# A change to a kernel

A Trainium2 kernel in raw Bass. Each change is traced through the code before it is run; then its result is given, and at the end why.

## The inputs

From the reference program:

~~~python
D_MODEL = 1024
BATCH = 1
SEQ = 1024
DEPTH = 1
N_META = 16
HEAD_DIM = 64
ATTN_HEADS = 8
ATTN_WIDTH = ATTN_HEADS * HEAD_DIM
CONV_WIDTH = D_MODEL - ATTN_WIDTH
CONV_GROUPS = CONV_WIDTH // HEAD_DIM
CONV_K = 3
BLOCK_Q = 128
N_EXPERT_GROUPS = 4
EXPERTS_PER_GROUP = 8
N_EXPERTS = N_EXPERT_GROUPS * EXPERTS_PER_GROUP
TOP_K = 2
D_EXPERT = 512
EXPERT_BLOCK = 128
EPS = 1e-6
MASK_VALUE = -1e30
SPLIT_SIZES = (ATTN_WIDTH, ATTN_WIDTH, ATTN_WIDTH, ATTN_HEADS, CONV_WIDTH, CONV_WIDTH, CONV_WIDTH)
PROJ_COLS = sum(SPLIT_SIZES)
SPLIT_POINTS = tuple(int(p) for p in np.cumsum(SPLIT_SIZES)[:-1])
kernel_name = "hymba_fox_shortconv_hiermoe_block"
_drawn_inputs = setup_inputs
def setup_inputs(seed: int = 0) -> dict:
    key = jax.random.key(seed)
    ks = jax.random.split(key, 20)
    def nrm(k, shape, scale):
        return jax.random.normal(k, shape, jnp.float32) * scale
    return {
        "x": nrm(ks[0], (BATCH, SEQ, D_MODEL), 1.0),
        "meta_tokens": nrm(ks[1], (N_META, D_MODEL), 1.0),
        "norm_mix_g": 1.0 + nrm(ks[2], (DEPTH, D_MODEL), 0.02),
        "w_in": nrm(ks[3], (DEPTH, D_MODEL, PROJ_COLS), D_MODEL ** -0.5),
        "b_forget": jax.random.uniform(ks[4], (DEPTH, ATTN_HEADS), jnp.float32, 1.0, 5.0),
        "q_norm_g": 1.0 + nrm(ks[5], (DEPTH, HEAD_DIM), 0.02),
        "k_norm_g": 1.0 + nrm(ks[6], (DEPTH, HEAD_DIM), 0.02),
        "conv_w": nrm(ks[7], (DEPTH, CONV_K, CONV_WIDTH), CONV_K ** -0.5),
        "attn_out_g": 1.0 + nrm(ks[8], (DEPTH, ATTN_WIDTH), 0.02),
        "conv_out_g": 1.0 + nrm(ks[9], (DEPTH, CONV_WIDTH), 0.02),
        "w_out": nrm(ks[10], (DEPTH, D_MODEL, D_MODEL), D_MODEL ** -0.5),
        "norm_ffn_g": 1.0 + nrm(ks[11], (DEPTH, D_MODEL), 0.02),
        "w_router_group": nrm(ks[12], (DEPTH, D_MODEL, N_EXPERT_GROUPS), D_MODEL ** -0.5),
        "b_router_group": nrm(ks[13], (DEPTH, N_EXPERT_GROUPS), 0.01),
        "w_router_expert": nrm(ks[14], (DEPTH, D_MODEL, N_EXPERTS), D_MODEL ** -0.5),
        "b_router_expert": nrm(ks[15], (DEPTH, N_EXPERTS), 0.01),
        "w_gate": nrm(ks[16], (DEPTH, N_EXPERTS, D_MODEL, D_EXPERT), D_MODEL ** -0.5),
        "w_up": nrm(ks[17], (DEPTH, N_EXPERTS, D_MODEL, D_EXPERT), D_MODEL ** -0.5),
        "w_down": nrm(ks[18], (DEPTH, N_EXPERTS, D_EXPERT, D_MODEL), D_EXPERT ** -0.5),
    }
def setup_inputs(seed=0):
    import zlib
    import numpy as np
    out = dict(_drawn_inputs(seed))
    spreads = {}
    factors = {'q_norm_g': 3.452,
     'k_norm_g': 3.147,
     'attn_out_g': 3.227,
     'conv_out_g': 3.105,
     'norm_ffn_g': 2.898,
     'b_router_group': 6.689,
     'b_router_expert': 5.342}
    for name, (base, spread) in spreads.items():
        noise = np.random.default_rng([zlib.crc32(name.encode()), seed]).standard_normal(out[name].shape)
        drawn = base * np.exp(spread * noise) if base else spread * noise
        out[name] = __import__('jax').numpy.asarray(drawn.astype(out[name].dtype))
    for name, factor in factors.items():
        out[name] = (out[name] * factor).astype(out[name].dtype)
    return out
~~~

## The kernel

This version passes the check below. Parts that the changes do not touch are left out, as marked.

~~~python
import concourse.bass as bass
from concourse import mybir
from contextlib import ExitStack
F32 = mybir.dt.float32
# ... lines 5 to 10 stand in the diff
P = 128
D = 1024
KT = D // P
T = 1024
NT = T // P
META = 16
KEYS = T + META
KPAD = KEYS + META
H = 8
HD = 64
AW = H * HD
CW = D - AW
CT = CW // P
AUG = HD + 2
NG = 4
NE = 32
EG = NE // NG
F = 512
FT = F // P
EPS = 1e-6
NEG = -1e30
MAX_OVER = 2 * T // P - 1
COLS = NE + MAX_OVER + 3
# ... lines 34 to 38 left out
BASE = 16512
class Plan:
    def __init__(self, nc, at, end):
        self.nc, self.at, self.end = nc, at, end
    def __call__(self, name, shape, dt=F32):
        n = 1
        for s in shape[1:]:
            n *= s
        size = n * (2 if dt == BF16 else 4)
        t = self.nc.alloc_sbuf_tensor_at(name, list(shape), dt, offset=self.at)
        self.at += -(-size // 32) * 32
        assert self.at <= self.end, (name, self.at, self.end)
        return t
# ... lines 52 to 84 left out
def groups(i):
    blocks = list(range(i + 2))
# ... lines 87 to 96 left out
def build(nc, x, meta, g_mix, w_in, b_forget, gq, gk, conv_w, g_attn, g_conv, w_out, g_ffn,
          w_rg, b_rg, w_re, b_re, w_gate, w_up, w_down, out):
    ctx = ExitStack()
    with ctx:
        def sem(name):
            return ctx.enter_context(nc.semaphore(name))
        top = BASE + 212800
        small = Plan(nc, BASE, BASE + 20000)
        ident = small("ident", [P, P])
# ... lines 106 to 118 left out
        gconvT = small("gconvT", [P, CT])
        convwT = small("convwT", [P, 3, CT])
        bf_b = small("bf_b", [P, H])
        gqk_b = small("gqk_b", [P, 2, HD])
        br_c = small("br_c", [NG + NE, 1])
        stat = small("stat", [P, 2, H])
        ms = small("ms", [P, 4])
        negmax = small("negmax", [P, 2])
        rowsum = small("rowsum", [P, 2, H])
        lT = small("lT", [P, T])
        logits = small("logits", [P, NT, NG + NE])
        tokcode = small("tokcode", [P, NT])
        gates = small("gates", [P, 2, NT])
        eps_b = small("eps_b", [P, 1])
        one_b = small("one_b", [P, 1])
# ... lines 134 to 140 stand in the diff
        p = Plan(nc, A0, top)
        uT = p("uT", [P, KT, KEYS])
        ring_at = p.at
        win = p("win", [P, 3, KT, AW + H])
        conv = p("conv", [P, CT, T])
        v_at = p.at
        v = p("v", [P, NT + 1, AW])
        qT_at = p.at
        qT = p("qT", [P, H, T])
        kT = p("kT", [P, H, KPAD])
        kn_at = p.at
        c_ = Plan(nc, qT_at, kn_at)
        xin = c_("xin", [P, 2, D])
        hn = c_("hn", [P, 2, D])
        sqj = c_("sqj", [P, D])
# ... lines 156 to 193 left out
        oc = Plan(nc, ring_at, v_at)
        rowhot = oc("rowhot", [P, 2 * NT, P])
        colhot = oc("colhot", [P, 2 * NT, COLS])
        over = oc("over", [P, 2, NE])
        nover = oc("nover", [P, NE])
        cnt = oc("cnt", [P, NE])
        bcmp = oc("bcmp", [P, MAX_OVER + 3, NE])
        r8 = [oc(f"r8_{n}", [P, 2, NT]) for n in range(10)]
        r4 = [oc(f"r4_{n}", [P, NT, NG]) for n in range(2)]
        tabf = [oc(f"tabf_{n}", [P, COLS]) for n in range(3)]
        iotag = oc("iotag", [P, NG])
        w_ = Plan(nc, v_at, top)
# ... lines 206 to 224 stand in the diff
        ONE_BANK = NH - H - 1
        def pt_bank(n, no):
            return 6 if no % 2 == 0 or n >= ONE_BANK else 2
        big = ps[:, :, :].rearrange("p b n -> p (b n)")
        def buf(job, width, rows=P):
            at = 3 * 512 * side(job)
            return big[0:rows, at:at + width]
        dram_u2 = nc.dram_tensor("u2_rows", [T, D], F32).ap()
        dram_h1 = nc.dram_tensor("h1_rows", [T, D], F32).ap()
        ys = nc.dram_tensor("expert_rows", [2 * T, D], F32).ap()
# ... lines 235 to 270 left out
        rows_out = sem("u2_rows_out")
        h1_out = sem("h1_rows_out")
        gexp_ready = sem("gexp_ready")
        route_ready = sem("route_ready")
        gate_ask = sem("gate_ask")
        gate_exp = sem("gate_exp")
# ... lines 277 to 303 stand in the diff
            eng.wait_ge(used[side(job)], uses(job))
        toks = [NT] + list(range(NT))
        def rows(t):
# ... lines 307 to 312 stand in the diff
        def width(i):
            return KPAD if i == NT - 1 else META + P * (i + 1)
        def banks(i):
            return -(-width(i) // 512)
# ... lines 317 to 323 left out
        def _(sp):
            w_in_k = w_in.rearrange("(k p) c -> p k c", p=P)
            def load_x(n):
                t = toks[n]
                if n >= 2:
                    sp.wait_ge(hn_ready, n - 1)
                src = meta[:, :] if t == NT else x[P * t:P * (t + 1), :]
                sp.dma_start(xin[0:rows(t), n % 2, :], src).then_inc(x_in[n % 2], 16)
            def load_chunk(u):
                s = u % 3
                if u >= 3:
                    wait_made(sp, ("B", u - 3))
# ... lines 336 to 339 left out
                else:
                    col = (COL_V, AW, 0)[u - CT]
                    n = AW + H if col == COL_V else AW
                    sp.dma_start(win[:, s, :, 0:n], w_in_k[:, :, col:col + n]).then_inc(win_in[s], 16)
# ... lines 344 to 355 left out
            wait_made(sp, ("Q", NT - 1))
            sp.dma_start(wo[:, :, :], w_out.rearrange("(k p) c -> p k c", p=P)).then_inc(wo_in, 16)
            sp.dma_start(gffn_b[:, :], g_ffn.partition_broadcast(P)).then_inc(wo_in, 16)
            for i in range(NT):
                if i:
                    wait_used(sp, ("W", i - 1))
                sp.dma_start(xr[:, :], x[P * i:P * (i + 1), :]).then_inc(xr_in, 16)
            sp.wait_ge(pv_done, NH)
            def load_expert(e, s):
                sp.dma_start(wg[:, s, :, :], w_gate[e].rearrange("(k p) f -> p k f", p=P)).then_inc(wg_in[s], 16)
                sp.dma_start(wu[:, s, :, :], w_up[e].rearrange("(k p) f -> p k f", p=P)).then_inc(wu_in[s], 16)
                sp.dma_start(wd[:, s, :, :], w_down[e].rearrange("(k p) f -> p k f", p=P)).then_inc(wd_in[s], 16)
            load_expert(0, 0)
# ... lines 369 to 395 stand in the diff
            def then(ins):
                count[0] += 1
                ins.then_inc(pool_step, 1)
                pool.wait_ge(pool_step, count[0])
            for tile_, value in ((ident, 0.0), (identb, 0.0), (maskb, 0.0), (tri, 1.0), (tris, 1.0),
                                 (ones, 1.0), (sel, 0.0), (eps_b, EPS), (one_b, 1.0), (blockones, 0.0), (lf, 0.0), (fz, 0.0), (kn, 1.0), (qn, 1.0)):
                then(nc.gpsimd.memset(tile_[:], value))
            for tile_, op, fill in ((ident, ALU.not_equal, 1.0), (identb, ALU.not_equal, 1.0)):
# ... lines 404 to 434 left out
            pool.wait_ge(conv_done, CT)
            nc.gpsimd.memset(kT[:, :, KEYS:], 0.0).then_inc(consts, 1)
            for i in range(NT):
                wait_used(pool, ("W", i))
# ... lines 439 to 449 stand in the diff
                pool.wait_ge(idx_ready, s + 1)
                nc.gpsimd.indirect_dma_start(
                    out=xg[:, s, :], out_offset=None, in_=dram_u2[:, :],
# ... lines 453 to 484 stand in the diff
        def _(pe):
            mm = nc.tensor.matmul
            def start(job):
                if uses(job) > 1:
                    pe.wait_ge(used[side(job)], uses(job) - 1)
            def done(job, last):
                last.then_inc(made[side(job)], 1)
            def turn_x(t, n):
# ... lines 493 to 496 left out
                for k in range(KT):
                    last = nc.tensor.transpose(buf(job, KT * P)[:, P * k:P * k + r],
                                               hn[0:r, n % 2, P * k:P * (k + 1)], ident[0:r, 0:r])
# ... lines 500 to 503 left out
            def channels(kind, c):
# ... lines 505 to 507 left out
                n_chunk, size, at = (2, 512, META) if kind == "B" else (3, (T + 2) // 3, META - 2)
                for j in range(n_chunk):
                    for k in range(KT):
                        last = mm(ps[:, 3 * side(job) + j, 0:size], win[:, c % 3, k, P * sect:P * (sect + 1)],
                                  uT[:, k, at + size * j:at + size * (j + 1)], start=(k == 0), stop=(k == KT - 1))
                done(job, last)
            def conv_mean(c):
# ... lines 515 to 517 left out
                for j in range(2):
                    last = mm(ps[:, 3 * side(job) + j, :], blockones[:, :], ysq[:, 512 * j:512 * (j + 1)],
                              start=True, stop=True)
                done(job, last)
            def tokens(job, slot, n_chunk, size):
# ... lines 523 to 525 left out
                for j in range(n_chunk):
                    for k in range(KT):
                        last = mm(ps[0:rows(t), 3 * side(job) + j, 0:size], uT[:, k, a:b],
                                  win[:, slot, k, size * j:size * (j + 1)], start=(k == 0), stop=(k == KT - 1))
                done(job, last)
            def turn_heads(job, n):
# ... lines 532 to 534 left out
                src, at = (kn, toks.index(t)) if kind == "KT" else (qn, t)
                r = rows(t)
                for h in range(H):
                    last = nc.tensor.transpose(buf(job, H * P)[0:AUG, P * h:P * h + r], src[0:r, at % 2, h, :],
                                               ident[0:r, 0:r])
                done(job, last)
            def scores(n):
# ... lines 542 to 546 left out
                size = width(i) // banks(i)
# ... lines 548 to 550 left out
                at = META + P * i - size * b
                done(job, mm(ps[:, b0 + b, at:size], identb[:, :], maskb[:, 0:size - at], start=False, stop=True))
            def turn(n, g):
# ... lines 554 to 560 left out
                for m, j in enumerate(groups(heads[n][0])[g]):
                    at = max(0, META + P * (j - 1))
                    last = nc.tensor.transpose(ps[:, pt_bank(n, no), P * m:P * (m + 1)],
                                               probs[:, n % 2, at:at + P], ident[:, :])
                last.then_inc(pt_made, 1)
            def times_v(n, part, parts):
# ... lines 567 to 570 left out
                blocks = [(g, j) for g, js in enumerate(gs) for j in js]
                for g, j in blocks[len(blocks) * part // parts:len(blocks) * (part + 1) // parts]:
# ... lines 573 to 577 left out
                    last = mm(ps[a:a + HD, OB, P * (h // 2):P * (h // 2 + 1)], v[0:r, t, HD * h:HD * (h + 1)],
                              pT[0:r, n % 2, P * j:P * (j + 1)], start=(j == 0), stop=(j == i + 1))
                    if j == i + 1:
                        last.then_inc(pv_done, 1)
            def extra(kind, i):
# ... lines 583 to 585 left out
                if kind == "N":
                    pe.wait_ge(l2_ready, i + 1)
                    last = nc.tensor.transpose(ps[0:H, b0, 0:P], l2[:, :], ident[:, :])
                elif kind == "M":
# ... lines 590 to 592 left out
                    for c in range(CT):
                        last = mm(ps[:, b0, P * c:P * (c + 1)], sel[:, c, :], l2T[:, :], start=False,
                                  stop=(c == CT - 1))
                elif kind == "W":
# ... lines 597 to 600 left out
                    for j in range(2):
                        for k in range(KT):
                            lhs = aT[:, k, :] if k < CT else conv[:, k - CT, P * i:P * (i + 1)]
                            last = mm(ps[:, b0 + j, :], lhs, wo[:, k, 512 * j:512 * (j + 1)],
                                      start=(k == 0), stop=(k == KT - 1))
                elif kind == "U":
                    pe.wait_ge(u2_ready, i + 1)
                    for k in range(KT):
                        last = nc.tensor.transpose(buf(job, D)[:, P * k:P * (k + 1)], u2[:, P * k:P * (k + 1)],
                                                   ident[:, :])
                else:
                    wait_used(pe, ("U", i))
                    for k in range(KT):
                        last = mm(ps[0:NG + NE, b0, 0:P], wr[:, k, :], u2T[:, k, :], start=(k == 0),
# ... lines 615 to 652 left out
            wait_used(pe, ("KT", NT - 1))
# ... lines 654 to 677 left out
            for t in range(NT):
                last = nc.tensor.transpose(ps[:, 3 * side(job), (NG + NE) * t:(NG + NE) * (t + 1)],
                                           lT[0:NG + NE, P * t:P * (t + 1)], ident[0:NG + NE, 0:NG + NE])
            done(job, last)
# ... lines 682 to 685 left out
            mm(ps[:, b0, 0:NT * NE], tris[:, :], both[:, :, :].rearrange("p t e -> p (t e)"), start=True, stop=False)
            mm(ps[:, b0, 0:NT * NE], ones[:, :], prev[:, 0:NT, :].rearrange("p t e -> p (t e)"),
               start=False, stop=True)
            done(job, mm(ps[:, b0, NT * NE:(NT + 1) * NE], ones[:, :], prev[:, NT, :], start=True, stop=True))
            job = ("TABLE", 0)
            start(job)
            pe.wait_ge(gate_ask, 3)
            for m in range(2 * NT):
                last = mm(ps[:, 3 * side(job), 0:COLS], rowhot[:, m, :], colhot[:, m, :],
# ... lines 695 to 731 stand in the diff
            A = nc.scalar.activation
            def then(ins):
                count[0] += 1
                ins.then_inc(act_step, 1)
                act.wait_ge(act_step, count[0])
            def inv_root(dst, src, scale):
                then(A(dst, src, ACT.Ln, bias=eps_b[0:dst.shape[0], :], scale=scale))
                return A(dst, dst, ACT.Exp, scale=-0.5)
            nc.scalar.preload_act_table_set("natural_log_exp_and_others")
            act.wait_ge(consts, 1)
            for n, t in enumerate(toks):
# ... lines 743 to 747 left out
                inv_root(ms[0:r, n % 2:n % 2 + 1], ms[0:r, n % 2:n % 2 + 1], 1.0 / D).then_inc(rs_ready, 1)
            def conv_root(c):
# ... lines 750 to 753 left out
                A(rsb[:, :], buf(("R", c), T), ACT.Ln, bias=eps_b[:, :]).then_inc(used[side(("R", c))], 1)
                wait_used(act, ("R", c))
                count[0] -= 1
                A(rsb[:, :], rsb[:, :], ACT.Exp, scale=-0.5).then_inc(rsb_ready, 1)
            for c in range(CT):
# ... lines 759 to 763 left out
                A(csb[:, :].rearrange("p (j n) -> p j n", j=3), ps[:, b0:b0 + 3, 0:(T + 2) // 3],
                  ACT.Copy).then_inc(used[side(job)], 1)
# ... lines 766 to 769 left out
                A(ysq[:, :], conv[:, c, :], ACT.Square).then_inc(ysq_ready, 1)
            for n, t in enumerate(toks):
# ... lines 772 to 776 left out
                A(fz[0:r, t, :], ps[0:r, b0 + 1, AW - VC:VC], ACT.Copy).then_inc(used[side(job)], 1)
# ... lines 778 to 781 left out
            A(fe[:, :, :], fe[:, :, :], ACT.Ln, bias=one_b[:, :]).then_inc(fe_ready, 1)
            n = 0
            for job in JOBS:
                kind, t = job[0], job[1]
                if kind in ("K", "Q"):
# ... lines 787 to 790 left out
                    A(sq[0:r, :], ps[0:r, 3 * side(job), :], ACT.Square).then_inc(sq_ready, 1)
# ... lines 792 to 794 left out
                elif kind in ("KT", "QT"):
# ... lines 796 to 799 left out
                    dst = kT[0:AUG, :, slice(*u_cols(t))] if kind == "KT" else qT[0:AUG, :, P * t:P * (t + 1)]
                    A(dst, buf(job, H * P)[0:AUG, :].rearrange("p (h n) -> p h n", h=H)[:, :, 0:r],
                      ACT.Copy).then_inc(used[side(job)], 1)
            def evict(n):
                for g, js in enumerate(groups(heads[n][0])):
                    no = group_no(n, g)
                    if no % 2:
# ... lines 807 to 809 left out
                        A(pT[:, n % 2, P * js[0]:P * (js[-1] + 1)], ps[:, pt_bank(n, no), 0:P * len(js)],
                          ACT.Copy).then_inc(pt_out[1], 1)
            def extra(kind, i):
                if kind == "ASQ":
# ... lines 814 to 816 left out
                    A(asq[:, :], ot[:, :], ACT.Square).then_inc(asq_ready, 1)
                elif kind == "ARS":
# ... lines 819 to 822 left out
                    A(rsa[:, :], ps[:, 3 * side(job), :], ACT.Ln).then_inc(used[side(job)], 1)
                    wait_used(act, job)
                    A(rsa[:, :], rsa[:, :], ACT.Exp, scale=-0.5).then_inc(rsa_ready, 1)
                elif kind == "URS":
                    wait_used(act, ("W", i))
                    then(A(u2sq[:, :], h1b[:, :], ACT.Square, accum_out=ms[:, 2:3]))
                    inv_root(ms[:, 2:3], ms[:, 2:3], 1.0 / D).then_inc(u2rs_ready, 1)
                else:
# ... lines 831 to 834 left out
                    A(u2T[:, :, :].rearrange("p k n -> p (k n)"), buf(job, D), ACT.Copy).then_inc(used[side(job)], 1)
            extras = {1: "ASQ", 3: "ARS", 5: "URS", 6: "U"}
            for n, (i, h) in enumerate(heads):
# ... lines 838 to 840 left out
                if n >= 2:
                    last = len(groups(heads[n - 2][0])) - 1
                    act.wait_ge(pt_made, group_no(n - 2, last) + 1)
                job = ("S", i, h)
                A(probs[:, n % 2, 0:width(i)].rearrange("p (b n) -> p b n", b=banks(i)),
# ... lines 846 to 849 left out
            evict(NH - 1)
            for kind in ("ASQ", "ARS", "URS", "U"):
                extra(kind, NT - 1)
            act.wait_ge(gate_ask, 1)
# ... lines 854 to 877 stand in the diff
            V = nc.vector
            def then(ins):
                count[0] += 1
                ins.then_inc(dve_step, 1)
                dve.wait_ge(dve_step, count[0])
# ... lines 883 to 887 left out
            def take_turned(t):
# ... lines 889 to 891 left out
                V.tensor_tensor(uT[:, :, a:b], buf(job, KT * P).rearrange("p (k n) -> p k n", k=KT)[:, :, 0:r],
                                bc(gmixT[:, :], [P, KT, r]), ALU.mult).then_inc(used[side(job)], 1)
            for n, t in enumerate(toks):
# ... lines 895 to 898 left out
                V.tensor_scalar(hn[0:r, n % 2, :], xin[0:r, n % 2, :], ms[0:r, n % 2:n % 2 + 1], None,
                                ALU.mult).then_inc(hn_ready, 1)
# ... lines 901 to 905 left out
            def conv_norm(c):
                dve.wait_ge(rsb_ready, c + 1)
                V.scalar_tensor_tensor(conv[:, c, :], conv[:, c, :], gconvT[:, c:c + 1], rsb[:, :],
                                       ALU.mult, ALU.mult).then_inc(conv_done, 1)
            for c in range(CT):
# ... lines 911 to 914 left out
                V.tensor_tensor(uc[:, :].rearrange("p (j n) -> p j n", j=3), ps[:, b0:b0 + 3, 0:(T + 2) // 3],
                                csb[:, :].rearrange("p (j n) -> p j n", j=3), ALU.mult).then_inc(used[side(job)], 1)
# ... lines 917 to 923 left out
                V.tensor_tensor(y, y, buf(job, T), ALU.mult).then_inc(used[side(job)], 1)
# ... lines 925 to 931 left out
            V.scalar_tensor_tensor(fe[:, :, :], fz[:, :, :], -1.0, fz[:, :, :], ALU.mult, ALU.max).then_inc(f_ready, 1)
# ... lines 933 to 951 left out
            for kind, t in [j for j in JOBS if j[0] in ("K", "Q")]:
# ... lines 953 to 956 left out
                V.tensor_reduce(stat[0:r, n % 2, :], sq[0:r, :].rearrange("p (h d) -> p h d", h=H), AX.X,
                                ALU.add).then_inc(ss_ready, 1)
                at = toks.index(t) if kind == "K" else t
                dst = (kn if kind == "K" else qn)[0:r, at % 2, :, :]
                if at >= 2:
                    wait_made(dve, ("KT", toks[at - 2]) if kind == "K" else ("QT", at - 2))
# ... lines 963 to 967 left out
                src = ps[0:r, 3 * side(job), :].rearrange("p (h d) -> p h d", h=H)
                V.tensor_tensor(dst[:, :, 0:HD], src, bc(stat[0:r, n % 2, :], [r, H, HD]),
                                ALU.mult).then_inc(used[side(job)], 1)
                wait_used(dve, job)
                if kind == "Q":
                    V.tensor_tensor(dst[:, :, 0:HD], dst[:, :, 0:HD],
                                    gqk_b[:, 0, :].unsqueeze(1).broadcast_to([P, H, HD]),
                                    ALU.mult).then_inc(kn_ready, 1)
                else:
                    dve.sem_inc(kn_ready, 1)
                n += 1
            def extra(kind, i):
                if kind == "O":
# ... lines 981 to 984 left out
                    V.tensor_tensor(l2[:, :], rowsum[:, i % 2, :], rowsum[:, i % 2, :],
                                    ALU.mult).then_inc(l2_ready, 1)
# ... lines 987 to 990 left out
                elif kind == "M":
# ... lines 992 to 994 left out
                    V.tensor_tensor(aT[:, :, :].rearrange("p k n -> p (k n)"), ot[:, :], rsa[:, :],
                                    ALU.mult).then_inc(aT_ready, 1)
                elif kind == "W":
# ... lines 998 to 1002 left out
                    V.tensor_tensor(h1b[:, :], buf(job, D), xr[:, :], ALU.add).then_inc(used[side(job)], 1)
                elif kind == "U2":
                    dve.wait_ge(u2rs_ready, i + 1)
                    if i:
                        dve.wait_ge(rows_out, 16 * i)
                        wait_made(dve, ("U", i - 1))
                    V.scalar_tensor_tensor(u2[:, :], h1b[:, :], ms[:, 2:3], gffn_b[:, :], ALU.mult,
                                           ALU.mult).then_inc(u2_ready, 1)
                else:
                    job = ("L", i)
                    wait_made(dve, job)
                    V.tensor_scalar(lT[0:NG + NE, P * i:P * (i + 1)], ps[0:NG + NE, 3 * side(job), 0:P],
                                    br_c[:, :], None, ALU.add).then_inc(used[side(job)], 1)
# ... lines 1016 to 1075 left out
            V.tensor_tensor(r4[0][:, :, :], gl, bc(gmax, [P, NT, NG]), ALU.subtract).then_inc(gate_ask, 1)
# ... lines 1077 to 1100 left out
            then(V.tensor_scalar(lim, iota128[:, 1:8], float(P), None, ALU.mult))
            c7 = cmp7[:, :, 0:7]
            then(V.tensor_tensor(c7, bc(cnt[:, :], [P, NE, 7]), lim.unsqueeze(1).broadcast_to([P, NE, 7]), ALU.is_gt))
            then(V.tensor_reduce(nover[:, :], c7, AX.X, ALU.add))
            then(V.tensor_copy(over[:, 0, :], nover[:, :]))
            cur = 0
            for d in (1, 2, 4, 8, 16):
                then(V.tensor_copy(over[:, 1 - cur, 0:d], over[:, cur, 0:d]))
                then(V.tensor_tensor(over[:, 1 - cur, d:], over[:, cur, d:], over[:, cur, 0:NE - d], ALU.add))
                cur = 1 - cur
            end = over[:, cur, :]
            begin = over[:, 1 - cur, :]
            NX = COLS - NE
            then(V.tensor_tensor(bcmp[:, 0:NX, :], end.unsqueeze(1).broadcast_to([P, NX, NE]),
                                 bc(iota128[:, 0:NX], [P, NX, NE]), ALU.is_le))
# ... lines 1116 to 1122 stand in the diff
                then(V.tensor_reduce(ovs[:, k, :], et[:, :, :], AX.X, ALU.add))
            lim1 = lim.unsqueeze(1).broadcast_to([P, 16, 7])
            c16 = t256[:, :, 8:15]
            flat = r8[4][:, :, :].rearrange("p k t -> p (k t)")
            then(V.tensor_tensor(c16, bc(flat, [P, 16, 7]), lim1, ALU.is_ge))
            then(V.tensor_reduce(r8[5][:, :, :].rearrange("p k t -> p (k t)"), c16, AX.X, ALU.add))
            then(V.scalar_tensor_tensor(row, jblk, -float(P), rank, ALU.mult, ALU.add))
            then(V.tensor_scalar(gt0, jblk, 0.0, None, ALU.is_gt))
            then(V.scalar_tensor_tensor(col, jblk, float(NE - 1), ovs, ALU.add, ALU.add))
            then(V.tensor_tensor(col, col, r8[3][:, :, :], ALU.subtract))
            then(V.tensor_tensor(col, col, gt0, ALU.mult))
            then(V.tensor_tensor(col, col, r8[3][:, :, :], ALU.add))
            code = r8[0][:, :, :]
            V.tensor_copy(code[:, 0, :], tokcode[:, :])
            then(V.tensor_scalar(code[:, 1, :], tokcode[:, :], float(T), None, ALU.add))
            for k in range(2):
                for t in range(NT):
                    m = NT * k + t
                    V.tensor_scalar(rowhot[:, m, :], iota128[:, :], row[:, k, t:t + 1], None, ALU.is_equal)
                    ins = V.tensor_scalar(colhot[:, m, :], iota128[:, 0:COLS], col[:, k, t:t + 1],
                                          code[:, k, t:t + 1], ALU.is_equal, ALU.mult)
# ... lines 1144 to 1147 left out
            V.tensor_copy(c, buf(job, COLS)).then_inc(used[side(job)], 1)
            wait_used(dve, job)
            then(V.tensor_scalar(pad, c, 0.5, float(NOWHERE), ALU.is_lt, ALU.mult))
            then(V.scalar_tensor_tensor(pad, c, -1.0, pad, ALU.add, ALU.add))
            V.tensor_copy(stab[:, :], pad)
# ... lines 1153 to 1176 stand in the diff
          "b_router_expert", "w_gate", "w_up", "w_down"]
def kernel(**inputs):
    import numpy as _np
    import concourse.bacc as _bacc
    from concourse import mybir as _mybir
# ... lines 1182 to 1194 left out
~~~

## The check

Each version is built for the chip and then run in the instruction-level simulator with its race detector on. The run must end, and the outputs must be finite and agree with the reference within bounds. A version can fail by a data race, a semaphore race, a deadlock, NaN or inf, wrong values, a read of memory that it has not written, or a refusal by the build. The simulator fills memory that was never written with NaN and refuses most reads of bytes that still belong to an earlier tile.

## Change 1, to the kernel above

~~~diff
--- before.py
+++ after.py
@@ -5,6 +5,7 @@
 BF16 = mybir.dt.bfloat16
 I32 = mybir.dt.int32
 U32 = mybir.dt.uint32
+F32R = mybir.dt.float32r
 ALU = mybir.AluOpType
 ACT = mybir.ActivationFunctionType
 AX = mybir.AxisListType
@@ -134,7 +135,7 @@
         gtab = small("gtab", [P, COLS], I32)
         stab = small("stab", [P, COLS], I32)
         bexp = small("bexp", [P, COLS], I32)
-        nblocks = small("nblocks", [P, 1], I32)
+        last_pair = small("last_pair", [P, 1], I32)
         idxg = small("idxg", [P, 2], I32)
         idxs = small("idxs", [P, 2], I32)
         A0 = small.at
@@ -206,19 +207,23 @@
         wg = w_("wg", [P, 2, KT, F])
         wu = w_("wu", [P, 2, KT, F])
         wd = w_("wd", [P, 2, FT, D])
-        e_ = Plan(nc, oc.at, v_at)
+        raw = {"g": wg, "u": wu, "d": wd}
+        f_ = Plan(nc, A0, v_at - 4 * (2 * 2 * D))
+        sil = f_("sil", [P, F])
+        hid = f_("hid", [P, F])
+        xh = f_("xh", [P, KT, P], F32R)
+        xl = f_("xl", [P, KT, P], F32R)
+        hh = f_("hh", [P, FT, P], F32R)
+        hl = f_("hl", [P, FT, P], F32R)
+        wh = f_("wh", [P, 2, KT, F], F32R)
+        wl = f_("wl", [P, 2, KT, F], F32R)
+        e_ = Plan(nc, v_at - 4 * (2 * 2 * D), v_at)
         xg = e_("xg", [P, 2, D])
         yb = e_("yb", [P, 2, D])
-        f_ = Plan(nc, A0, ring_at)
-        xT = f_("xT", [P, KT, P])
-        sil = f_("sil", [P, F])
-        hid = f_("hid", [P, F])
-        hidT = f_("hidT", [P, FT, P])
-        g_ = Plan(nc, f_.at, ring_at)
-        h1t = g_("h1t", [P, 2, D])
         l_ = Plan(nc, v_at, top)
-        y0 = l_("y0", [P, 2, D])
-        y1 = l_("y1", [P, 2, D])
+        h1t = l_("h1t", [P, NT, D])
+        y0 = l_("y0", [P, NT, D])
+        y1 = l_("y1", [P, NT, D])
         ps = ctx.enter_context(nc.psum_tensor("ps", [P, 8, 512], F32))
         OB = 7
         NH = H * NT
@@ -277,27 +282,27 @@
         wg_in = [sem("wg_in_0"), sem("wg_in_1")]
         wu_in = [sem("wu_in_0"), sem("wu_in_1")]
         wd_in = [sem("wd_in_0"), sem("wd_in_1")]
-        g_done = sem("g_done")
-        u_done = sem("u_done")
-        y_done = [sem("y_done_0"), sem("y_done_1")]
         xg_in = [sem("xg_in_0"), sem("xg_in_1")]
         x_turned = sem("x_turned")
-        xT_dve = sem("xT_dve")
-        xT_act = sem("xT_act")
+        xh_ready = sem("xh_ready")
+        xl_ready = sem("xl_ready")
+        w_high = {m: sem(f"high_parts_{m}") for m in "gud"}
+        w_low = {m: sem(f"low_parts_{m}") for m in "gud"}
+        w_used = sem("halves_used")
         sil_ready = sem("sil_ready")
         hid_ready = sem("hid_ready")
         hid_turned = sem("hid_turned")
-        hidT_ready = sem("hidT_ready")
-        yb_dve = sem("yb_dve")
-        yb_act = sem("yb_act")
+        hh_ready = sem("hh_ready")
+        hl_ready = sem("hl_ready")
+        y_taken = sem("y_taken")
         ys_out = [sem("ys_out_0"), sem("ys_out_1")]
         idx_ready = sem("idx_ready")
         pool_pass = sem("pool_pass")
         yb_free = sem("yb_free")
         all_out = sem("all_expert_rows_out")
-        y_in = [sem("y_in_0"), sem("y_in_1")]
+        y_in = sem("y_in")
         fin_ready = sem("fin_ready")
-        fin_out = [sem("fin_out_0"), sem("fin_out_1")]
+        fin_out = sem("fin_out")
         def wait_made(eng, job):
             eng.wait_ge(made[side(job)], uses(job))
         def wait_used(eng, job):
@@ -307,6 +312,17 @@
             return META if t == NT else P
         def u_cols(t):
             return (0, META) if t == NT else (META + P * t, META + P * (t + 1))
+        w_in_sems = {"g": wg_in, "u": wu_in, "d": wd_in}
+        def used_after(m, b):
+            if m == "last d":
+                return 6 * b + 6
+            if isinstance(b, int) and b == 0 and m != "d":
+                return {"g": 2, "u": 4}[m]
+            return 6 * b + {"g": 0, "u": 2, "d": 10}[m]
+        def half(t, s, n):
+            size = KT * F // 2
+            k = t[:, s, :, :].rearrange("p k f -> p (k f)")
+            return k[:, size * n:size * (n + 1)]
         heads = [(i, h) for i in range(NT) for h in range(H)]
         qk = [("K", t) for t in toks] + [("Q", t) for t in range(NT)]
         NPAR = 12
@@ -369,27 +385,19 @@
             wait_used(sp, ("W", NT - 1))
             load_expert(1, 1)
             sp.wait_ge(route_ready, 1)
-            nb = sp.value_load(nblocks[0:1, 0:1], min_val=NE, max_val=NE + MAX_OVER)
-            with sp.Fori(2, nb, 2) as i:
+            last = sp.value_load(last_pair[0:1, 0:1], min_val=NE - 2, max_val=NE + MAX_OVER - 1)
+            with sp.Fori(2, last + 2, 2) as i:
                 for s in range(2):
                     e = sp.value_load(bexp[0:1, bass.ds(i + s, 1)], min_val=0, max_val=NE - 1)
-                    sp.wait_ge(g_done, i + s - 1)
-                    sp.dma_start(wg[:, s, :, :], w_gate[bass.ds(e, 1)].rearrange("o (k p) f -> p (o k) f", p=P)
-                                 ).then_inc(wg_in[s], 16)
-                    sp.wait_ge(u_done, i + s - 1)
-                    sp.dma_start(wu[:, s, :, :], w_up[bass.ds(e, 1)].rearrange("o (k p) f -> p (o k) f", p=P)
-                                 ).then_inc(wu_in[s], 16)
-                    sp.wait_ge(y_done[s], i // 2)
-                    sp.dma_start(wd[:, s, :, :], w_down[bass.ds(e, 1)].rearrange("o (k p) f -> p (o k) f", p=P)
-                                 ).then_inc(wd_in[s], 16)
+                    for m, src in (("g", w_gate), ("u", w_up), ("d", w_down)):
+                        sp.wait_ge(w_low[m], 2 * (i + s) - 2)
+                        sp.dma_start(raw[m][:, s, :, :], src[bass.ds(e, 1)].rearrange("o (k p) f -> p (o k) f", p=P)
+                                     ).then_inc(w_in_sems[m][s], 16)
             sp.wait_ge(all_out, 1)
             for t in range(NT):
-                s = t % 2
-                if t >= 2:
-                    sp.wait_ge(fin_out[s], 16 * (t // 2))
                 for dst, src in ((h1t, dram_h1[P * t:P * (t + 1), :]), (y0, ys[P * t:P * (t + 1), :]),
                                  (y1, ys[T + P * t:T + P * (t + 1), :])):
-                    sp.dma_start(dst[:, s, :], src).then_inc(y_in[s], 16)
+                    sp.dma_start(dst[:, t, :], src).then_inc(y_in, 16)
         @block.gpsimd
         def _(pool):
             count = [0]
@@ -439,11 +447,11 @@
                 pool.dma_start(dram_h1[P * i:P * (i + 1), :], h1b[:, :]).then_inc(h1_out, 16)
                 pool.wait_ge(u2_ready, i + 1)
                 pool.dma_start(dram_u2[P * i:P * (i + 1), :], u2[:, :]).then_inc(rows_out, 16)
-            pool.wait_ge(rows_out, 16 * NT)
-            pool.wait_ge(route_ready, 1)
             nc.gpsimd.memset(xg[:], 0.0).then_inc(pool_step, 1)
             count[0] += 1
             pool.wait_ge(pool_step, count[0])
+            pool.wait_ge(rows_out, 16 * NT)
+            pool.wait_ge(route_ready, 1)
             last_token, last_row = pool.to_reg(T - 1), pool.to_reg(2 * T - 1)
             for s in range(2):
                 nc.gpsimd.tensor_copy(idxg[:, s:s + 1], gtab[:, s:s + 1]).then_inc(idx_ready, 1)
@@ -453,32 +461,33 @@
                     in_offset=bass.IndirectOffsetOnAxis(ap=idxg[:, s:s + 1].bitcast(U32), axis=0),
                     bounds_check=last_token, oob_is_err=False).then_inc(xg_in[s], 16)
                 pool.sem_inc(yb_free, 1)
-            nb = pool.value_load(nblocks[0:1, 0:1], min_val=NE, max_val=NE + MAX_OVER)
-            with pool.Fori(0, nb, 2) as i:
+            last = pool.value_load(last_pair[0:1, 0:1], min_val=NE - 2, max_val=NE + MAX_OVER - 1)
+            def gather(b, s):
+                pool.wait_ge(x_turned, b - 1)
+                nc.gpsimd.tensor_copy(idxg[:, s:s + 1], gtab[:, bass.ds(b, 1)]).then_inc(idx_ready, 1)
+                pool.wait_ge(idx_ready, 2 * b - 1)
+                pool.sem_inc(pool_pass, 1)
+                nc.gpsimd.indirect_dma_start(
+                    out=xg[:, s, :], out_offset=None, in_=dram_u2[:, :],
+                    in_offset=bass.IndirectOffsetOnAxis(ap=idxg[:, s:s + 1].bitcast(U32), axis=0),
+                    bounds_check=last_token, oob_is_err=False).then_inc(xg_in[s], 16)
+            def scatter(b, s, n_idx):
+                nc.gpsimd.tensor_copy(idxs[:, s:s + 1], stab[:, bass.ds(b, 1)]).then_inc(idx_ready, 1)
+                pool.wait_ge(idx_ready, n_idx)
+                pool.wait_ge(y_taken, b + 2)
+                pool.sem_inc(pool_pass, 1)
+                nc.gpsimd.indirect_dma_start(
+                    out=ys[:, :], in_=yb[:, s, :], in_offset=None,
+                    out_offset=bass.IndirectOffsetOnAxis(ap=idxs[:, s:s + 1].bitcast(U32), axis=0),
+                    bounds_check=last_row, oob_is_err=False).then_inc(ys_out[s], 16)
+                pool.wait_ge(ys_out[s], 16 * ((b - s) // 2 + 1))
+                pool.sem_inc(yb_free, 1)
+            with pool.Fori(0, last, 2) as i:
                 for s in range(2):
-                    nc.gpsimd.tensor_copy(idxs[:, s:s + 1], stab[:, bass.ds(i + s, 1)]).then_inc(idx_ready, 1)
-                    pool.wait_ge(idx_ready, 2 * (i + s) + 3)
-                    pool.wait_ge(yb_dve, i + s + 2)
-                    pool.wait_ge(yb_act, i + s + 2)
-                    pool.sem_inc(pool_pass, 1)
-                    nc.gpsimd.indirect_dma_start(
-                        out=ys[:, :], in_=yb[:, s, :], in_offset=None,
-                        out_offset=bass.IndirectOffsetOnAxis(ap=idxs[:, s:s + 1].bitcast(U32), axis=0),
-                        bounds_check=last_row, oob_is_err=False).then_inc(ys_out[s], 16)
-                    pool.wait_ge(x_turned, i + s + 1)
-                    nc.gpsimd.tensor_copy(idxg[:, s:s + 1], gtab[:, bass.ds(i + s + 2, 1)]).then_inc(idx_ready, 1)
-                    pool.wait_ge(idx_ready, 2 * (i + s) + 4)
-                    pool.sem_inc(pool_pass, 1)
-                    nc.gpsimd.indirect_dma_start(
-                        out=xg[:, s, :], out_offset=None, in_=dram_u2[:, :],
-                        in_offset=bass.IndirectOffsetOnAxis(ap=idxg[:, s:s + 1].bitcast(U32), axis=0),
-                        bounds_check=last_token, oob_is_err=False).then_inc(xg_in[s], 16)
-                    pool.wait_ge(ys_out[s], 16 * (i // 2 + 1))
-                    pool.sem_inc(yb_free, 1)
-            pairs = (nb + 1) // 2
+                    gather(i + s + 2, s)
+                    scatter(i + s, s, 2 * (i + s) + 4)
             for s in range(2):
-                pool.wait_ge(ys_out[s], 16 * pairs)
-                pool.wait_ge(xg_in[s], 16 * pairs + 16)
+                scatter(last + s, s, 2 * last + 3 + s)
             pool.wait_ge(h1_out, 16 * NT)
             pool.sem_inc(all_out, 1)
         @block.tensor
@@ -695,37 +704,58 @@
                           start=(m == 0), stop=(m == 2 * NT - 1))
             done(job, last)
             pe.wait_ge(route_ready, 1)
-            nb = pe.value_load(nblocks[0:1, 0:1], min_val=NE, max_val=NE + MAX_OVER)
-            with pe.Fori(0, nb, 2) as i:
+            final = pe.value_load(last_pair[0:1, 0:1], min_val=NE - 2, max_val=NE + MAX_OVER - 1)
+            def turn_tokens(b, s):
+                pe.wait_ge(xg_in[s], 16 * ((b - s) // 2 + 1))
+                for k in range(KT):
+                    last = nc.tensor.transpose(big[:, P * k:P * (k + 1)], xg[:, s, P * k:P * (k + 1)], ident[:, :])
+                last.then_inc(x_turned, 1)
+            def product(m, b, slot, first):
+                if first:
+                    pe.wait_ge(xl_ready, b + 1)
+                for n in range(2):
+                    pe.wait_ge(w_low[m], 2 * b + n + 1)
+                    for k in range(KT // 2 * n, KT // 2 * (n + 1)):
+                        o = ps[:, 2 if m == "g" else 3, :]
+                        mm(o, xh[:, k, :], wh[:, slot, k, :], start=(k == 0), stop=False)
+                        mm(o, xh[:, k, :], wl[:, slot, k, :], start=False, stop=False)
+                        last = mm(o, xl[:, k, :], wh[:, slot, k, :], start=False, stop=(k == KT - 1))
+                    last.then_inc(w_used, 1)
+            def turn_hidden(b):
+                pe.wait_ge(hid_ready, b + 1)
+                for k in range(FT):
+                    last = nc.tensor.transpose(ps[:, 4, P * k:P * (k + 1)], hid[:, P * k:P * (k + 1)], ident[:, :])
+                last.then_inc(hid_turned, 1)
+            def down(b, slot):
+                pe.wait_ge(hl_ready, b + 1)
+                pe.wait_ge(y_taken, b + 1)
+                for n in range(2):
+                    pe.wait_ge(w_low["d"], 2 * b + n + 1)
+                    for k in range(FT // 2 * n, FT // 2 * (n + 1)):
+                        for j in range(2):
+                            o, r = ps[:, 5 + j, :], 2 * k + j
+                            mm(o, hh[:, k, :], wh[:, slot, r, :], start=(k == 0), stop=False)
+                            mm(o, hh[:, k, :], wl[:, slot, r, :], start=False, stop=False)
+                            last = mm(o, hl[:, k, :], wh[:, slot, r, :], start=False, stop=(k == FT - 1))
+                    last.then_inc(w_used, 1)
+            def blocks(b, s, more):
+                pe.wait_ge(sil_ready, b + 1)
+                product("g", b + 1, s, True)
+                turn_hidden(b)
+                product("u", b + 1, 1 - s, False)
+                if more:
+                    turn_tokens(b + 2, s)
+                down(b, s)
+            turn_tokens(0, 0)
+            product("g", 0, 0, True)
+            product("u", 0, 1, False)
+            turn_tokens(1, 1)
+            with pe.Fori(0, final, 2) as i:
                 for s in range(2):
-                    pair = i // 2 + 1
-                    pe.wait_ge(xg_in[s], 16 * pair)
-                    for k in range(KT):
-                        last = nc.tensor.transpose(big[:, P * k:P * (k + 1)], xg[:, s, P * k:P * (k + 1)], ident[:, :])
-                    last.then_inc(x_turned, 1)
-                    pe.wait_ge(wg_in[s], 16 * pair)
-                    pe.wait_ge(xT_dve, i + s + 1)
-                    pe.wait_ge(xT_act, i + s + 1)
-                    for k in range(KT):
-                        last = mm(ps[:, 2, :], xT[:, k, :], wg[:, s, k, :], start=(k == 0), stop=(k == KT - 1))
-                    last.then_inc(g_done, 1)
-                    pe.wait_ge(wu_in[s], 16 * pair)
-                    for k in range(KT):
-                        last = mm(ps[:, 3, :], xT[:, k, :], wu[:, s, k, :], start=(k == 0), stop=(k == KT - 1))
-                    last.then_inc(u_done, 1)
-                    pe.wait_ge(hid_ready, i + s + 1)
-                    for k in range(FT):
-                        last = nc.tensor.transpose(ps[:, 4, P * k:P * (k + 1)], hid[:, P * k:P * (k + 1)], ident[:, :])
-                    last.then_inc(hid_turned, 1)
-                    pe.wait_ge(wd_in[s], 16 * pair)
-                    pe.wait_ge(hidT_ready, i + s + 1)
-                    pe.wait_ge(yb_dve, i + s + 1)
-                    pe.wait_ge(yb_act, i + s + 1)
-                    for j in range(2):
-                        for k in range(FT):
-                            last = mm(ps[:, 5 + j, :], hidT[:, k, :], wd[:, s, k, 512 * j:512 * (j + 1)],
-                                      start=(k == 0), stop=(k == FT - 1))
-                    last.then_inc(y_done[s], 1)
+                    blocks(i + s, s, True)
+            blocks(final, 0, False)
+            turn_hidden(final + 1)
+            down(final + 1, 1)
         @block.scalar
         def _(act):
             count = [0]
@@ -854,24 +884,53 @@
             A(r4[0][:, :, :], r4[0][:, :, :], ACT.Exp)
             A(r8[0][:, 0, :], r8[0][:, 0, :], ACT.Exp).then_inc(gate_exp, 1)
             act.wait_ge(route_ready, 1)
-            nc.scalar.sem_inc(yb_act, 1)
-            nb = act.value_load(nblocks[0:1, 0:1], min_val=NE, max_val=NE + MAX_OVER)
-            with act.Fori(0, nb, 2) as i:
+            nc.scalar.sem_inc(y_taken, 1)
+            last = act.value_load(last_pair[0:1, 0:1], min_val=NE - 2, max_val=NE + MAX_OVER - 1)
+            def high_x(b):
+                act.wait_ge(x_turned, b + 1)
+                A(xh[:, :, :].rearrange("p k n -> p (k n)"), big[:, 0:D], ACT.Copy).then_inc(xh_ready, 1)
+            def high(m, b, s, slot, after):
+                act.wait_ge(w_in_sems[m][s], 16 * ((b - s) // 2 + 1))
+                for n in range(2):
+                    if after is not None:
+                        act.wait_ge(w_used, after - 5 + n)
+                    A(half(wh, slot, n), half(raw[m], s, n), ACT.Copy).then_inc(w_high[m], 1)
+            def silu(b):
+                act.wait_ge(w_used, used_after("g", b))
+                A(sil[:, :], ps[:, 2, :], ACT.Silu).then_inc(sil_ready, 1)
+            def high_hidden(b):
+                act.wait_ge(hid_turned, b + 1)
+                A(hh[:, :, :].rearrange("p k n -> p (k n)"), ps[:, 4, :], ACT.Copy).then_inc(hh_ready, 1)
+            def take_y(b, s, after):
+                act.wait_ge(w_used, after)
+                act.wait_ge(yb_free, b + 1)
+                A(yb[:, s, :], big[:, 5 * 512:7 * 512], ACT.Copy).then_inc(y_taken, 1)
+            def blocks(b, s, more):
+                high("u", b + 1, 1 - s, 1 - s, used_after("u", b + 1))
+                high_hidden(b)
+                silu(b + 1)
+                high("d", b, s, s, used_after("d", b))
+                if more:
+                    high_x(b + 2)
+                    high("g", b + 2, s, 1 - s, used_after("g", b + 2))
+                take_y(b, s, used_after("d", b))
+            high_x(0)
+            high("g", 0, 0, 0, None)
+            high("u", 0, 0, 1, None)
+            silu(0)
+            high("g", 1, 1, 0, used_after("g", 1))
+            high_x(1)
+            with act.Fori(0, last, 2) as i:
                 for s in range(2):
-                    act.wait_ge(x_turned, i + s + 1)
-                    A(xT[:, KT // 2:, :].rearrange("p k n -> p (k n)"), ps[:, 1, :], ACT.Copy).then_inc(xT_act, 1)
-                    act.wait_ge(g_done, i + s + 1)
-                    A(sil[:, :], ps[:, 2, :], ACT.Silu).then_inc(sil_ready, 1)
-                    act.wait_ge(hid_turned, i + s + 1)
-                    A(hidT[:, :, :].rearrange("p k n -> p (k n)"), ps[:, 4, :], ACT.Copy).then_inc(hidT_ready, 1)
-                    act.wait_ge(y_done[s], i // 2 + 1)
-                    act.wait_ge(yb_free, i + s + 1)
-                    A(yb[:, s, 512:], ps[:, 6, :], ACT.Copy).then_inc(yb_act, 1)
+                    blocks(i + s, s, True)
+            blocks(last, 0, False)
+            high_hidden(last + 1)
+            high("d", last + 1, 1, 1, used_after("last d", last + 1))
+            take_y(last + 1, 1, used_after("last d", last + 1))
             for t in range(NT):
                 act.wait_ge(fin_ready, t + 1)
-                act.dma_start(out[P * t:P * (t + 1), :], h1t[:, t % 2, :]).then_inc(fin_out[t % 2], 16)
-            for s in range(2):
-                act.wait_ge(fin_out[s], 16 * (NT // 2))
+                act.dma_start(out[P * t:P * (t + 1), :], h1t[:, t, :]).then_inc(fin_out, 16)
+            act.wait_ge(fin_out, 16 * NT)
         @block.vector
         def _(dve):
             count = [0]
@@ -1116,7 +1175,8 @@
             then(V.tensor_reduce(tabf[0][:, 0:NX], bcmp[:, 0:NX, :], AX.X, ALU.add))
             V.tensor_scalar(bexp[:, NE:], tabf[0][:, 0:NX], float(NE - 1), None, ALU.min)
             V.tensor_copy(bexp[:, 0:NE], iota128[:, 0:NE])
-            V.tensor_scalar(nblocks[:, :], end[:, NE - 1:NE], float(NE), None, ALU.add)
+            then(V.tensor_scalar(last_pair[:, :], end[:, NE - 1:NE], float(NE - 1), None, ALU.add))
+            V.tensor_scalar(last_pair[:, :], last_pair[:, :], -2, None, ALU.bitwise_and)
             then(V.tensor_tensor(begin, end, nover[:, :], ALU.subtract))
             for k, one in ((0, one0), (1, one1)):
                 then(V.tensor_tensor(et[:, :, :], one[:, :, :], begin.unsqueeze(1).broadcast_to([P, NT, NE]), ALU.mult))
@@ -1153,24 +1213,50 @@
             then(V.tensor_scalar(hi, c, T + 0.5, -float(T), ALU.is_gt, ALU.mult))
             V.tensor_tensor(gtab[:, :], pad, hi, ALU.add).then_inc(route_ready, 1)
             dve.wait_ge(route_ready, 1)
-            dve.sem_inc(yb_dve, 1)
-            nb = dve.value_load(nblocks[0:1, 0:1], min_val=NE, max_val=NE + MAX_OVER)
-            with dve.Fori(0, nb, 2) as i:
+            last = dve.value_load(last_pair[0:1, 0:1], min_val=NE - 2, max_val=NE + MAX_OVER - 1)
+            def rest(dst, src, high_part):
+                return V.tensor_tensor(dst, src, high_part.bitcast(F32), ALU.subtract)
+            def low_x(b):
+                dve.wait_ge(xh_ready, b + 1)
+                rest(xl[:, :, :].rearrange("p k n -> p (k n)"), big[:, 0:D],
+                     xh[:, :, :].rearrange("p k n -> p (k n)")).then_inc(xl_ready, 1)
+            def low(m, b, s, slot):
+                for n in range(2):
+                    dve.wait_ge(w_high[m], 2 * b + n + 1)
+                    rest(half(wl, slot, n), half(raw[m], s, n), half(wh, slot, n)).then_inc(w_low[m], 1)
+            def hidden(b):
+                dve.wait_ge(sil_ready, b + 1)
+                dve.wait_ge(w_used, used_after("u", b))
+                V.tensor_tensor(hid[:, :], sil[:, :], ps[:, 3, :], ALU.mult).then_inc(hid_ready, 1)
+            def low_hidden(b):
+                dve.wait_ge(hh_ready, b + 1)
+                rest(hl[:, :, :].rearrange("p k n -> p (k n)"), ps[:, 4, :],
+                     hh[:, :, :].rearrange("p k n -> p (k n)")).then_inc(hl_ready, 1)
+            def blocks(b, s, more):
+                low("u", b + 1, 1 - s, 1 - s)
+                low_hidden(b)
+                low("d", b, s, s)
+                hidden(b + 1)
+                if more:
+                    low_x(b + 2)
+                    low("g", b + 2, s, 1 - s)
+            low_x(0)
+            low("g", 0, 0, 0)
+            low("u", 0, 0, 1)
+            hidden(0)
+            low("g", 1, 1, 0)
+            low_x(1)
+            with dve.Fori(0, last, 2) as i:
                 for s in range(2):
-                    dve.wait_ge(x_turned, i + s + 1)
-                    V.tensor_copy(xT[:, 0:KT // 2, :].rearrange("p k n -> p (k n)"), ps[:, 0, :]).then_inc(xT_dve, 1)
-                    dve.wait_ge(sil_ready, i + s + 1)
-                    dve.wait_ge(u_done, i + s + 1)
-                    V.tensor_tensor(hid[:, :], sil[:, :], ps[:, 3, :], ALU.mult).then_inc(hid_ready, 1)
-                    dve.wait_ge(y_done[s], i // 2 + 1)
-                    dve.wait_ge(yb_free, i + s + 1)
-                    V.tensor_copy(yb[:, s, 0:512], ps[:, 5, :]).then_inc(yb_dve, 1)
+                    blocks(i + s, s, True)
+            blocks(last, 0, False)
+            low_hidden(last + 1)
+            low("d", last + 1, 1, 1)
             for t in range(NT):
-                s = t % 2
-                dve.wait_ge(y_in[s], 48 * (t // 2 + 1))
-                then(V.scalar_tensor_tensor(h1t[:, s, :], y0[:, s, :], gates[:, 0, t:t + 1], h1t[:, s, :],
+                dve.wait_ge(y_in, 48 * (t + 1))
+                then(V.scalar_tensor_tensor(h1t[:, t, :], y0[:, t, :], gates[:, 0, t:t + 1], h1t[:, t, :],
                                             ALU.mult, ALU.add))
-                V.scalar_tensor_tensor(h1t[:, s, :], y1[:, s, :], gates[:, 1, t:t + 1], h1t[:, s, :],
+                V.scalar_tensor_tensor(h1t[:, t, :], y1[:, t, :], gates[:, 1, t:t + 1], h1t[:, t, :],
                                        ALU.mult, ALU.add).then_inc(fin_ready, 1)
 _ORDER = ["x", "meta_tokens", "norm_mix_g", "w_in", "b_forget", "q_norm_g", "k_norm_g", "conv_w", "attn_out_g",
           "conv_out_g", "w_out", "norm_ffn_g", "w_router_group", "b_router_group", "w_router_expert",
~~~

### Trace

1. Hunks in order.
   - `F32R` is added.
   - `nblocks` becomes `last_pair`.
   - Layout: `f_` runs from A0 and holds `sil`, `hid`, `xh`, `xl`, `hh`, `hl`, `wh`, `wl`. `xg`/`yb` sit in the last 16384 bytes below `v_at`. `h1t`, `y0`, `y1` get NT slots each at `v_at`.
   - Semaphores: `w_high`, `w_low`, `w_used`, `y_taken`, `xh_ready`/`xl_ready` and `hh_ready`/`hl_ready` are new. `y_in` and `fin_out` shrink from two semaphores to one.
   - Helpers `used_after` and `half` are added.
   - SP: refills wait on `w_low`; the final loads lose their `fin_out` wait.
   - Pool: the `xg` memset moves ahead of two waits, and `gather`/`scatter` become helpers.
   - PE, ACT, DVE: pipelined expert loop with split operands and a new last pair.
   - Routing: a `bitwise_and` rounds the pair. Final combine: waits on `y_in`.

2. Space. `uT` 33280 + `win` 49920 + `conv` 16384 = 99584 bytes from A0 to `v_at`; less 16384 gives 83200. `f_` needs 2048+2048+4096+4096+2048+2048+32768+32768 = 81920, which fits. `xg`+`yb` = 16384, exact. `h1t`+`y0`+`y1` = 3 × 32768 = 98304, the same as `wg`+`wu`+`wd`, which already fitted.

3. Overlaps. `xg` and `yb` lie exactly on `conv`. Does the earlier memset hit a live `conv`? The pool loop has passed `wait_used(pool, ("W", i))` for i = 7, so PE has finished its last `conv` read. `wh` slot 1 covers A0+32768 to A0+49152. The routing tiles start at 33280 and end at 49088: 8192+3200+256+128+128+2304+640+256+672+32 = 15808. ACT writes `wh` only after `route_ready`, incremented by the DVE instruction that last reads `pad` and `hi`. Closed. The placement of `h1b` and `u2` is left out. The `u2` copy is covered because `high_x(0)` follows the gather issued after `rows_out`. The last `h1_out` is waited for only at the end, and an `h1b` overlap is not judged here.

4. `last_pair` = (end+31) & −2. For 32 blocks: 31 → 30. For 33: 32. For 47: 46. The declared range 30..46 holds, and column 47 is inside COLS = 50. The Trainium skill says an immediate in bit-vector mode is raw bits, so an int −2 is the intended mask. The first instruction is ordered by `then`; the second precedes `route_ready` on the strict-FIFO Vector queue.

5. `w_used` on PE: g0 ends at 2, u0 at 4, g1 6, u1 8, d0 10, g2 12, u2 14, d1 16. `used_after` gives g0 2, u0 4, g1 6, u1 8, d0 10. A middle trip b=16: g17 102, u17 104, d16 106, matching 6b+6, 6b+8, 6b+10. For last block L, d(L−1) ends at 6L+4 and d(L) at 6L+6, which is "last d".

6. Half slots. ACT writes g0:0, u0:1, g1:0, u1:1, d0:0, g2:1, u2:0, d1:1, g3:0, alternating. PE reads g1:0, u1:1, d0:0, g2:1, u2:0, d1:1, matching. The wait `after - 5 + n` names half n of the product two earlier: for u1, 3+n, which are u0's counts 3 and 4. `wl` is written after `w_high`, so it inherits that order. For d, `half` is flat 2048 elements and r = 2k+j names the same row of 512.

7. Raw refill: `w_low[m] >= 2 * (i + s) - 2`; block 2 needs 2, both halves of block 0. DVE's `rest` follows ACT's copy, so both readers are finished. `wg_in[s]` has one DMA outstanding.

8. PSUM. Bank 2: `blocks(b)` waits for `sil_ready` b+1 before g(b+1). Bank 3: `turn_hidden(b)` waits for `hid_ready` b+1 before u(b+1). Banks 0/1: g(b+1) waited for `xl_ready` b+2 before `turn_tokens(b+2)`. Bank 4: `down(b-1)` waited for `hl_ready` b. Banks 5/6: `y_taken` b+1. ACT and DVE read banks 0/1 and 4 in turn through `xh_ready` and `hh_ready`. Each bank's group starts once, at k=0.

9. SBUF reuse. `sil` is rewritten after `hid_turned` b+1, which implies `hidden(b)` ran. `hid` is rewritten after `hh_ready` b+1. `xh` is rewritten after `x_turned` b+3, which follows u(b+1). `hh` is rewritten after `take_y(b-1)` waited for d(b−1). `xl` and `hl` follow `xh` and `hh`.

10. Pool. `idx_ready` begins at 2; gather(2) makes 3 = 2·2−1; scatter(0) makes 4; gather(3) 5; scatter(1) 6. The tail is 2·last+3 and 2·last+4. `yb_free` starts at 2; `take_y(2)` needs 3, after scatter(0). Is there a cycle? `take_y(b)` follows `high_x(b+2)`, which needs gather(b+2), issued before scatter(b). PE's `turn_tokens(b+2)` precedes `down(b)`. The orders agree, and trip last ends without a gather. No deadlock.

11. Operands. ACT and DVE write F32R tiles in SBUF; each product has F32R on both sides. `rest` takes at most one PSUM input, and all start at partition 0. The three partial products preserve precision beyond a single reduced product. No refusal follows from these lines.

12. Final loads. SP issues, with no wait between them, 3 × 8 = 24 DMAs, each `.then_inc(y_in, 16)`. DVE does `dve.wait_ge(y_in, 48 * (t + 1))`. For t=0 the target is 48 of an eventual 384. Are the first three DMAs the only ones able to supply it? Previously `y_in[s]` was split, and `fin_out[s]` kept tile t+2 from being issued before tile t was finished, so only three DMAs shared a semaphore. Both guards are gone.

13. Could the common SP queue close this? The Trainium skill's DMA page says completion is not FIFO per issuing engine, and that two in-flight DMAs sharing a semaphore let later engine completions fill an earlier count while data is stale. Each DMA adds 16 as sixteen separate engine completions, so 48 can include increments from tile 1 while a share of `y1[:, 0]` is outstanding. The same holds at 96 through 336; only 384 at t=7 is unambiguous. No other wait on DVE orders these loads.

14. `fin_out` also collects eight DMAs, but its only wait is 16·NT, the full total, so it is sound. Reuse of `v_at` is ordered by `all_out`, behind every scatter and thus every weight read.

15. Weighing: the expert pipeline counts close. The remaining fault is the partial waits on `y_in`, present on every run as an ambiguity even if timing happens to deliver good data. It also leaves reads of `h1t`, `y0`, `y1` unordered with their loads, but the primary defect is the wait that different increments can meet. The forecast is a semaphore race, with some chance that the detector treats one queue's DMAs as ordered.

Verdict before the run: it fails with a semaphore race (chance of passing: 23 in 100).

### Result

The version failed with a semaphore race.

~~~text
SemaphoreRace: DVE (I-5817) waits for semaphore $178 y_in >= 48, which can be met by SP (I-306) (incremented it to 16), SP (I-307) (incremented it to 32), SP (I-308) (incremented it to 48) and also by SP (I-320) (incremented it to 240), SP (I-321) (incremented it to 256), SP (I-322) (incremented it to 272): on hardware the wait may pass after either.
~~~

## Trying a fix

Steps 12 and 13 found this: DVE's wait for 48 on `y_in` counts tile 0's loads I-306 to I-308, while I-320 to I-322 stand unordered beside it. Each tile needs its own count; per-tile semaphores keep all 24 loads in flight. `fin_out` is waited in full.

~~~diff
--- before.py
+++ after.py
@@ -301,5 +301,5 @@
         yb_free = sem("yb_free")
         all_out = sem("all_expert_rows_out")
-        y_in = sem("y_in")
+        y_in = [sem(f"y_in_{t}") for t in range(NT)]
         fin_ready = sem("fin_ready")
         fin_out = sem("fin_out")
@@ -398,5 +398,5 @@
                 for dst, src in ((h1t, dram_h1[P * t:P * (t + 1), :]), (y0, ys[P * t:P * (t + 1), :]),
                                  (y1, ys[T + P * t:T + P * (t + 1), :])):
-                    sp.dma_start(dst[:, t, :], src).then_inc(y_in, 16)
+                    sp.dma_start(dst[:, t, :], src).then_inc(y_in[t], 16)
         @block.gpsimd
         def _(pool):
@@ -1254,5 +1254,5 @@
             low("d", last + 1, 1, 1)
             for t in range(NT):
-                dve.wait_ge(y_in, 48 * (t + 1))
+                dve.wait_ge(y_in[t], 48)
                 then(V.scalar_tensor_tensor(h1t[:, t, :], y0[:, t, :], gates[:, 0, t:t + 1], h1t[:, t, :],
                                             ALU.mult, ALU.add))
~~~

Three loads give `y_in[t]` exactly 48, the full total, so no other increment can meet the wait and all three tiles have landed. The patch adds seven semaphores to a numbering that had reached 178 at `y_in`, which likely fits. The main remaining risk is a fault hidden by this one, such as a wrong value in the split products. Chance of passing: 82 in 100.

The patched version passed the check.

The pass agrees with the count by which 48 on `y_in[t]` is the full sum of tile t's three loads; the patched version was not run on a chip. The patch cures the fault. It keeps the 24 loads without a wait between them and gives up only the single semaphore, for seven more. Step 3 left `h1b` open over left-out lines, and no fault showed there. The three hunks form one repair and ran together.

## Why change 1 failed

A count names particular loads only if every other increment of that semaphore is ordered after the wait, or after the increments that the wait counted. Loads issued one behind the other on SP have neither order: by the Trainium skill's DMA page, a load raises its semaphore in parts as engines finish, and completion is not FIFO per issuing engine. Before the change `y_in[s]` and SP's `sp.wait_ge(fin_out[s], 16 * (t // 2))` protected these lines. A chip would be exposed too: DVE could combine stale `h1t`, `y0` or `y1` (not run).

The trace in hindsight. The fault was reached by its real cause, and steps 12 and 13, which decided it, hold. The recounts agree: 81920 of 83200 bytes, routing tiles ending at 49088, `w_used` 102, 104 and 106 at b = 16, tail `idx_ready` counts 2·last+3 and 2·last+4.

Step 3 left the place of `h1b` open because its lines are left out. Step 4 assumed how the builder encodes −2, and step 11 how it treats the F32R operands and precision. The patched version keeps all of this and the single `fin_out`, so these doubts are settled for the check, not for a chip.

To carry over. When a change merges per-slot DMA semaphores or drops the wait that limited loads in flight, compare each wait value with the sum of every DMA that may be issued on that semaphore before the wait passes; where nothing orders those DMAs among themselves, only a wait for that full sum names its loads, as `fin_out` at 16 * NT does.
